# A change to a kernel

A Trainium2 kernel in raw Bass. Each change is traced through the code before it is run; then its result is given, and at the end why.

## The inputs

From the reference program:

~~~python
D_MODEL = 1024
BATCH = 1
SEQ = 512
DEPTH = 2
N_MIXERS = 2
EPS = 1e-6
LRU_WIDTH = 1280
LRU_BLOCKS = 10
LRU_BLOCK_W = LRU_WIDTH // LRU_BLOCKS
LRU_CONV = 4
LRU_C = 8.0
N_HEADS = 16
HEAD_DIM = 64
N_KV = 4
GROUP = N_HEADS // N_KV
N_BRANCH = 3
CMP_BLOCK = 32
CMP_STRIDE = 16
CMP_HIDDEN = 256
SEL_BLOCK = 64
N_SELECT = 8
WINDOW = 512
Q_BLOCK = 64
FORCED_BONUS = 1e4
NEG = -1e30
Q_COLS = N_HEADS * HEAD_DIM
KV_COLS = 2 * N_KV * HEAD_DIM
NSA_IN = Q_COLS + N_BRANCH * KV_COLS + N_BRANCH * N_HEADS
D_FF = 3072
FFN_CONV = 3
GRID_W = 64
Q_BLOCK_2 = 128
N_BRANCHES = 4
BRANCH_WIDTH = 256
A_Q_HEADS = 4
A_KV_HEADS = 2
A_HEAD_DIM = 64
ROPE_THETA = 10000.0
SSM_HEADS = 4
SSM_HEAD_DIM = 64
SSM_GROUPS = 2
SSM_STATE = 128
SSM_CONV = 5
SSM_CHUNK = 128
DIFF_HEADS = 4
DIFF_QK_DIM = 32
DIFF_V_DIM = 64
REL_BUCKETS = 32
REL_MAX_DIST = 128
SGU_GROUPS = 4
SGU_GROUP_DIM = 64
SGU_CHUNK = 128
N_EXPERTS = 16
EC_CAPACITY = 2
D_FF_EXPERT = 1024
PLE_DIM = 256
IN_WIDTH = sum(IN_SIZES)
def setup_inputs(seed=0):
    out = dict(first_inputs(seed))
    for name, value in second_inputs(seed + 1).items():
        if name != "x":
            out[name + "_2"] = value
    return out
def setup_inputs(seed=0):
    import zlib
    import numpy as np
    out = dict(_drawn_inputs(seed))
    spreads = {}
    factors = {'nsa_cmp_b1': 4.101,
     'g_qnorm_2': 8.0,
     'g_knorm_2': 8.0,
     'conv_b_2': 2.722,
     'd_skip_2': 4.017,
     'lambda_q2_2': 3.868,
     'lambda_k2_2': 5.006,
     'g_sgu_2': 2.762,
     'b_spatial_2': 2.82,
     'g_ple_2': 4.461}
    for name, (base, spread) in spreads.items():
        noise = np.random.default_rng([zlib.crc32(name.encode()), seed]).standard_normal(out[name].shape)
        drawn = base * np.exp(spread * noise) if base else spread * noise
        out[name] = __import__('jax').numpy.asarray(drawn.astype(out[name].dtype))
    for name, factor in factors.items():
        out[name] = (out[name] * factor).astype(out[name].dtype)
    return out
~~~

## The kernel

This version passes the check below. Parts that the changes do not touch are left out, as marked.

~~~python
from contextlib import ExitStack, contextmanager
import numpy as np
import concourse.bass as bass
from concourse import mybir
F32 = mybir.dt.float32
U32 = mybir.dt.uint32
F32R = mybir.dt.float32r
ALU = mybir.AluOpType
ACT = mybir.ActivationFunctionType
X = mybir.AxisListType.X
P = 128
TOK = 512
TT = TOK // P
D = 1024
KD = D // P
EPS = 1e-6
# ... lines 17 to 21 left out
FF = 3072
FF_N = FF // P
FF_K = 3
HEADS, KV, GROUP, HD = 16, 4, 4, 64
CMP, STRIDE, CMP_HID = 32, 16, 256
# ... lines 27 to 30 left out
NB = 4
SSM_H, SSM_K = 4, 5
DIFF_D = 32
BUCKETS = 32
# ... lines 35 to 41 left out
SPAN = TOK + 3 * P
def param_columns():
# ... lines 44 to 51 left out
    at, out = 0, {}
# ... lines 53 to 55 left out
    return out, at
def const_tables():
    p = np.arange(P)[:, None]
    eye = np.eye(P)
    tables = {
# ... lines 61 to 66 stand in the diff
        "tok": np.tile(np.arange(TOK, dtype=float), (P, 1)),
        "tok_p": np.arange(P)[:, None] + P * np.arange(TT)[None, :],
# ... lines 69 to 89 left out
    at, cols, parts = 0, {}, []
# ... lines 91 to 108 left out
        self.source, self.first, self.slots, self.width = source, first, slots, width
        self.units = source.shape[0]
        self.before = None
# ... lines 112 to 131 left out
def build(nc, io):
# ... lines 133 to 137 left out
    def sbuf(name, shape, dt=F32, parts=False):
# ... lines 139 to 141 left out
        return whole.enter_context(nc.sbuf_tensor(name, shape, dt))
    XT = sbuf("XT", [P, KD, TOK])
    HT = sbuf("HT", [P, KD, TOK], parts=True)
# ... lines 145 to 149 left out
    SM = sbuf("SM", [P, 512])
    PS = whole.enter_context(nc.psum_tensor("PS", [P, 8, TOK], F32))
    def par(name, i=0, n=1):
        at, _ = pcol[name]
        return PAR[:, bass.ds(at + i, n)]
    def cst(name, a=0, n=None):
        at, w = ccol[name]
        n = w - a if n is None else n
        return CST[:, at + a:at + a + n]
    def ar(chunk, n=1):
        return AR[:, chunk * TOK:(chunk + n) * TOK]
    def wk(chunk, n=1):
        return WK[:, chunk * TOK:(chunk + n) * TOK]
    def arc(chunk):
        return AR[:, bass.ds(chunk * TOK, TOK)]
    def bank(b, a=0, n=TOK):
        return PS[:, b, a:a + n]
# ... lines 167 to 171 left out
    def stage(names):
        names = names.split()
        stack = ExitStack()
        last["n"] += 1
        sems = [stack.enter_context(nc.semaphore(f"st{last['n']}_{n}")) for n in names]
        s = dict(zip(names, sems))
        with nc.Block() as block:
            old = last["sems"]
            if old:
                @block.gpsimd
                def _(pool):
                    for x in old:
                        pool.sem_clear(x)
            yield block, s
        if last["stack"]:
            last["stack"].close()
        last["sems"], last["stack"] = sems, stack
    def slot(w, j):
        return RING[:, w.first + j, 0:w.width]
    def prefetch(sp, w):
        w.before = [fills[w.first + j] for j in range(w.slots)]
        for j in range(w.slots):
            sp.dma_start(slot(w, j), w.source[j]).then_inc(filled[w.first + j], 16)
            fills[w.first + j] += 16 * (w.units // w.slots)
    def stream(sp, w, used):
        with sp.Fori(1, w.units // w.slots) as i:
            for j in range(w.slots):
                sp.wait_ge(used, (i - 1) * w.slots + j + 1)
                sp.dma_start(slot(w, j), w.source[bass.ds(i * w.slots + j, 1)].rearrange("a p n -> p (a n)")
# ... lines 201 to 241 stand in the diff
        return nc.scalar.activation(r(out), x, ACT.Copy)
    def low_part(out, x, high):
        return nc.vector.tensor_tensor(r(out), x, r(high).bitcast(F32), ALU.subtract)
    def three(out, w_high, w_low, x_high, x_low, start, stop):
        nc.tensor.matmul(out, r(w_high), r(x_high), start=start, stop=False)
        nc.tensor.matmul(out, r(w_high), r(x_low), start=False, stop=False)
        return nc.tensor.matmul(out, r(w_low), r(x_high), start=False, stop=stop)
    def split_weights(pool, s, w, high, used, width=None):
        width = w.width if width is None else width
        def trip(i):
            for j in range(w.slots):
                arrived(pool, w, j, i)
                u = i * w.slots + j
                if not isinstance(i, int) or u >= 2:
                    pool.wait_ge(used, u - 1)
                h, x = high[j % 2][:, 0:width], slot(w, j)[:, 0:width]
                parts = lambda ap: ap.rearrange("p (k m) -> p k m", m=P)
                ones = cst("ones").unsqueeze(1).to_broadcast([P, width // P, P])
                nc.gpsimd.tensor_tensor(parts(r(h)), parts(x), ones, ALU.mult).then_inc(s["w_high"], 1)
                pool.wait_ge(s["w_high"], u + 1)
                nc.gpsimd.tensor_tensor(r(x), x, r(h).bitcast(F32), ALU.subtract).then_inc(s["w_split"], 1)
# ... lines 263 to 265 left out
    def weight_high(act, s, w, u, j, trip, high, used, width=None):
        width = w.width if width is None else width
        arrived(act, w, j, trip)
        if not isinstance(u, int) or u >= 2:
            act.wait_ge(used, u - 1)
        high_part(high[j % 2][:, 0:width], slot(w, j)[:, 0:width]).then_inc(s["w_high"], 1)
    def weight_low(dve, s, w, u, j, high, width=None):
        width = w.width if width is None else width
        dve.wait_ge(s["w_high"], u + 1)
        x = slot(w, j)[:, 0:width]
        low_part(x, x, high[j % 2][:, 0:width]).then_inc(s["w_split"], 1)
    def in_unit(w, j, b, high, xs, k0=0, ready=None):
        for k, (x_high, x_low) in enumerate(xs):
            if ready:
                ready(k)
# ... lines 281 to 291 stand in the diff
                    following(sp)
                stream(sp, w, s["used"])
# ... lines 294 to 303 left out
            def _(pe):
                def unit(i, j, u):
                    first, final = isinstance(i, int) and u == 0, isinstance(i, int) and u == w.units - 1
                    pe.wait_ge(s["lows"], 2 * u + 2)
                    for m in range(KD):
                        at = slice(m * P, (m + 1) * P)
                        mm = three(bank(m), WH[j % 2][:, at], slot(w, j)[:, at], XH[j % 2], src(u), first, final)
                        if final:
                            mm.then_inc(s["banked"], 1)
# ... lines 313 to 318 stand in the diff
                    arrived(act, w, j, i)
                    if not isinstance(i, int) or u >= 2:
                        act.wait_ge(s["used"], u - 1)
# ... lines 322 to 327 stand in the diff
                    dve.wait_ge(s["highs"], 2 * u + 2)
                    low_part(src(u), src(u), XH[j % 2]).then_inc(s["lows"], 1)
                    low_part(slot(w, j), slot(w, j), WH[j % 2]).then_inc(s["lows"], 1)
                unit_loop(dve, unit)
                for m in range(KD):
                    dve.wait_ge(s["banked"], m + 1)
                    nc.vector.tensor_tensor(XT[:, m], XT[:, m], bank(m), ALU.add).then_inc(s["added"], 1)
# ... lines 335 to 338 left out
    with stage("x par const") as (block, s):
        @block.sync
        def _(sp):
            sp.dma_start(XT[:, :, :], io["xT"].rearrange("p (k t) -> p k t", k=KD)).then_inc(s["x"], 16)
            sp.dma_start(PAR[:, :], io["params"]).then_inc(s["par"], 16)
# ... lines 344 to 346 left out
            sp.wait_ge(s["par"], 16)
# ... lines 348 to 363 left out
    WH = [wk(13, 2), wk(15, 2)]
    XH, XL = [wk(k) for k in range(KD)], [HT[:, k] for k in range(KD)]
# ... lines 366 to 391 left out
                pe.sem_inc(s["used"], 2)
# ... lines 393 to 489 left out
    def ffn(l, following):
        AB = [WK[:, 10 * TOK + j * 516:10 * TOK + j * 516 + TOK + FF_K - 1] for j in range(2)]
        CV = [wk(13 + j) for j in range(2)]
        WH = [wk(15, 2), wk(17, 2)]
        XH, XL = [wk(k) for k in range(KD)], [HT[:, k] for k in range(KD)]
        w = ff_in[l]
        with stage("used a_copied conv gelu gated b_free dve_step padded" + NORM + SPLIT) as (block, s):
            @block.sync
            def _(sp):
                prefetch(sp, ff_out[l])
# ... lines 500 to 518 stand in the diff
                def unit(i, j, final=False):
                    n = i * 2 + j
                    act.wait_ge(s["used"], 2 * n + 1)
                    nc.scalar.activation(AB[j][:, FF_K - 1:], bank(j), ACT.Copy).then_inc(s["a_copied"], 1)
                    if not final:
                        weight_high(act, s, w, 2 * n + 2, 2 - 2 * j, i + j, WH, s["used"])
                    act.wait_ge(s["conv"], n + 1)
                    nc.scalar.activation(CV[j], CV[j], ACT.Gelu_apprx_tanh,
                                         bias=par("ffn_cb", l * FF_N + n)).then_inc(s["gelu"], 1)
                    if not final:
                        weight_high(act, s, w, 2 * n + 3, 3 - 2 * j, i + j, WH, s["used"])
# ... lines 530 to 535 left out
            def _(dve):
                v = nc.vector
                dve.sem_inc(s["b_free"], 2)
# ... lines 539 to 546 stand in the diff
                    dve.wait_ge(s["a_copied"], n + 1)
                    step(v.tensor_scalar(CV[j], AB[j][:, 0:TOK], cw(0), None, ALU.mult))
                    step(v.scalar_tensor_tensor(out=CV[j], in0=AB[j][:, 1:1 + TOK], scalar=cw(1), in1=CV[j],
                                                op0=ALU.mult, op1=ALU.add))
                    v.scalar_tensor_tensor(out=CV[j], in0=AB[j][:, 2:2 + TOK], scalar=cw(2), in1=CV[j],
                                           op0=ALU.mult, op1=ALU.add).then_inc(s["conv"], 1)
                    if not final:
                        weight_low(dve, s, w, 2 * n + 2, 2 - 2 * j, WH)
                    dve.wait_ge(s["gelu"], n + 1)
                    dve.wait_ge(s["used"], 2 * n + 2)
                    v.tensor_tensor(arc(n), CV[j], bank(2 + j), ALU.mult).then_inc(s["gated"], 1)
                    if not final:
                        weight_low(dve, s, w, 2 * n + 3, 3 - 2 * j, WH)
                    dve.wait_ge(s["gated"], n + 1)
                    dve.sem_inc(s["b_free"], 1)
# ... lines 562 to 567 left out
    nsa_in = Weights(io["nsa_in"], 0, 4, D)
# ... lines 569 to 657 left out
    WH = [ar(20, 2), ar(22, 2)]
    XH, XL = [wk(k) for k in range(KD)], [wk(12 + k) for k in range(KD)]
    with stage("in_proj free v_in g_w w2 gate_in v_out gates gates_seen" + NORM + SPLIT) as (block, s):
        @block.sync
        def _(sp):
            prefetch(sp, nsa_v)
            sp.dma_start(WG, io["nsa_gate"]).then_inc(s["g_w"], 16)
            sp.dma_start(W2, io["nsa_w2"]).then_inc(s["w2"], 16)
            stream(sp, nsa_in, s["in_proj"])
# ... lines 667 to 680 stand in the diff
                    for k in range(KD):
                        mm = nc.tensor.matmul(bank(4 + u, t * P, P), HT[:, k, t * P:(t + 1) * P],
                                              slot(nsa_v, u)[:, k * P:(k + 1) * P], start=(k == 0), stop=(k == KD - 1))
                mm.then_inc(s["v_in"], 1)
            pe.wait_ge(s["g_w"], 16)
            pe.wait_ge(s["free"], 17)
            for t in range(TT):
                for k in range(KD):
                    mm = nc.tensor.matmul(bank(0, t * 48, 48), HT[:, k, t * P:(t + 1) * P], WG[:, k * 48:(k + 1) * 48],
                                          start=(k == 0), stop=(k == KD - 1))
            mm.then_inc(s["gate_in"], 1)
# ... lines 692 to 698 stand in the diff
                act.wait_ge(s["in_proj"], n + 1)
                nc.scalar.activation(arc(n), bank(n % 4), ACT.Copy, scale=-HD ** -0.5 if n < 8 else 1.0).then_inc(s["free"], 1)
                if n + 2 < 16:
                    weight_high(act, s, nsa_in, n + 2, (n + 2) % 4, (n + 2) // 4, WH, s["in_proj"])
            act.wait_ge(s["gate_in"], 1)
            nc.scalar.activation(GT, bank(0, 0, TT * 48).rearrange("p (t c) -> p t c", t=TT),
# ... lines 705 to 712 stand in the diff
                nc.vector.tensor_copy(VT[:, :, u * P:(u + 1) * P],
                                      bank(4 + u).rearrange("p (t c) -> p t c", t=TT)).then_inc(s["v_out"], 1)
# ... lines 715 to 724 left out
    with stage("used blocks hidden turned act_in padded k_in v_in k_out v_out") as (block, s):
# ... lines 726 to 731 left out
        def _(dve):
            for v in range(2):
                for h in range(2):
                    for q in range(2):
                        rows = slice(64 * q, 64 * q + 64)
                        for a in range(2):
                            for odd in range(2):
                                src = ar(8 + 2 * v + h)[rows].rearrange("p (c l o) -> p o l c", l=STRIDE // 2, o=2)
                                at, _ = pcol["cmp_pos"]
                                first = at + v * CMP + a * STRIDE
# ... lines 742 to 803 left out
    with stage("scored maxed exped weighed turned copied summed_v biased o_copied dve_step") as (block, s):
# ... lines 805 to 844 left out
                        mm = nc.tensor.transpose(bank(6, m * P, P), SB[n % 3][:, m, 0:P], cst("ident"))
                    else:
                        for kb in range(t + 1):
                            mm = nc.tensor.transpose(bank(6 + m, kb * P, P), SB[n % 3][:, m, kb * P:(kb + 1) * P], cst("ident"))
# ... lines 849 to 915 left out
        def _(dve):
# ... lines 917 to 940 left out
            def weigh(n):
                c, compressed, t, br = place(n)
                dve.wait_ge(s["exped"], counted(n))
                if compressed:
                    first = 2 * GROUP * (c // GROUP) + c % GROUP
# ... lines 946 to 982 left out
    def head_norm_act(act, s, n, src):
        nc.scalar.activation(wk(10), src, ACT.Square).then_inc(s["hn_squared"], 1)
        act.wait_ge(s["hn_mean"], n + 1)
        nc.scalar.activation(wk(11), wk(11), ACT.Sqrt).then_inc(s["hn_root"], 1)
    def head_norm_dve(dve, s, step, n, b, out, src, gain):
        dve.wait_ge(s["hn_summed"], n + 1)
        nc.vector.tensor_scalar(wk(11), bank(b), 1.0 / 64, EPS, ALU.mult, ALU.add).then_inc(s["hn_mean"], 1)
# ... lines 990 to 993 left out
    def mix_project(l):
        w, wv = mix_in[l], mix_v[l]
        WH = [RING[:, 7, 0:D], wk(10, 2)]
        XH, XL = [wk(k) for k in range(KD)], [wk(12 + k) for k in range(KD)]
        with stage("used_v in_proj free dt_w rest_in v_in v_out dt_out" + NORM + SPLIT) as (block, s):
            @block.sync
            def _(sp):
                prefetch(sp, wv)
                sp.dma_start(WDT, io["mix_dt"][l]).then_inc(s["dt_w"], 16)
                stream(sp, w, s["in_proj"])
                stream(sp, wv, s["used_v"])
# ... lines 1005 to 1017 stand in the diff
                    mm = nc.tensor.matmul(bank(0), slot(wv, 0)[:, k * P:(k + 1) * P], HT[:, k],
# ... lines 1019 to 1038 left out
            def _(act):
                act.sem_inc(s["free"], 4)
# ... lines 1041 to 1043 left out
                for n in range(16):
                    act.wait_ge(s["in_proj"], n + 1)
                    nc.scalar.activation(arc(n), bank(n % 4), ACT.Copy).then_inc(s["free"], 1)
                    if n + 2 < 16:
                        weight_high(act, s, w, n + 2, (n + 2) % 4, (n + 2) // 4, WH, s["in_proj"])
                act.wait_ge(s["rest_in"], 1)
                nc.scalar.activation(ar(DU + 1), bank(0), ACT.Copy).then_inc(s["dt_out"], 1)
                act.wait_ge(s["rest_in"], 2)
# ... lines 1052 to 1059 stand in the diff
                    nc.vector.tensor_copy(VM[:, :, u * P:(u + 1) * P],
                                          bank((4, 5, 6, 7, 1)[u]).rearrange("p (t c) -> p t c", t=TT)).then_inc(s["v_out"], 1)
# ... lines 1062 to 1092 left out
                act.sem_inc(s["copied"], COPIED)
# ... lines 1094 to 1180 left out
                        mm = nc.tensor.transpose(bank(0, (w * TT + t) * 8, 8), rows[:, t * P:(t + 1) * P], cst("ident")[0:8, 0:8])
# ... lines 1182 to 1185 left out
                        mm = nc.tensor.transpose(bank(1 + c, t * P, P), ar(SX + c)[:, t * P:(t + 1) * P], cst("ident"))
# ... lines 1187 to 1223 left out
                    mm = nc.tensor.matmul(bank(0), cst("ones"), wk(2 + c), start=(c == 0), stop=(c == 1))
# ... lines 1225 to 1286 left out
                v.tensor_scalar(wk(4), bank(0), 1.0 / BW, EPS, ALU.mult, ALU.add).then_inc(s["mean"], 1)
# ... lines 1288 to 1292 left out
    BIAS = ar(7, 7).rearrange("p (h m) -> p h m", h=4)
# ... lines 1294 to 1322 left out
                nc.tensor.matmul(bank(7, 0, 2), cst("ones")[0:DIFF_D], LAM[0:DIFF_D, 0:2], start=True, stop=True).then_inc(s["lam_in"], 1)
# ... lines 1324 to 1333 left out
                act.sem_inc(s["copied"], COPIED)
# ... lines 1335 to 1379 left out
                v.tensor_scalar(SM[:, 112:116], SM[:, 112:116], 1.0 / BW, EPS, ALU.mult, ALU.add).then_inc(s["mean"], 1)
# ... lines 1381 to 1390 left out
                    v.tensor_tensor(wk(BR + 6 + c), ar(DU + c), bank(c), ALU.mult).then_inc(s["done"], 1)
# ... lines 1392 to 1401 left out
                        mm = nc.tensor.matmul(out, cst("ones")[0:1, 0:64], BSP[:, g * P:(g + 1) * P], start=False, stop=True)
                mm.then_inc(s["mixed"], 1)
    def merge(l):
        w = branch[l]
        SG, PR = [wk(j) for j in range(4)], [wk(4 + j) for j in range(4)]
        WH = [RING[:, 6], RING[:, 7]]
        X = [HT[:, k] for k in range(KD)] + [wk(BR + k) for k in range(2 * NB)]
        XH = [ar(8 + k) for k in range(KD + 2 * NB)]
        with stage("gates_in gates free dve_step" + SPLIT) as (block, s):
# ... lines 1411 to 1426 left out
            def _(act):
# ... lines 1428 to 1432 left out
                def unit(i, j, ahead=True):
                    n = i * NB + j
                    act.wait_ge(s["gates_in"], n + 1)
                    if ahead:
                        weight_high(act, s, w, n + 2, (j + 2) % NB, i + (j + 2) // NB, WH, s["gates_in"])
                    act.wait_ge(s["free"], n + 1)
                    nc.scalar.activation(SG[j], bank(j), ACT.Sigmoid).then_inc(s["gates"], 1)
# ... lines 1440 to 1445 left out
            def _(dve):
                v = nc.vector
                dve.sem_inc(s["free"], NB)
# ... lines 1449 to 1455 left out
                def unit(i, j, ahead=True):
                    n = i * NB + j
                    if ahead:
                        weight_low(dve, s, w, n + 2, (j + 2) % NB, WH)
                    dve.wait_ge(s["gates"], n + 1)
                    v.tensor_tensor(PR[j], SG[j], bank(4 + j), ALU.mult).then_inc(s["free"], 1)
                    dve.wait_ge(s["free"], n + 1 + NB)
                    if j:
                        step(v.tensor_tensor(PR[0] if j < NB - 1 else arc(i), PR[0], PR[j], ALU.add))
# ... lines 1465 to 1478 left out
    def route(l, pw):
# ... lines 1480 to 1484 left out
        VALS, IDF = wk(19)[0:EXPERTS, 0:CAP], wk(19)[0:EXPERTS, CAP:2 * CAP]
        IDX = wk(19)[0:EXPERTS, 2 * CAP:3 * CAP].bitcast(U32)
        with stage("w_in logits act_exp aff_t tok_t tok_out aff_ready picked sel_in sel_out rows_in hots dve_step" + NORM) as (block, s):
            @block.sync
            def _(sp):
# ... lines 1490 to 1492 left out
                prefetch(sp, ple_w[l])
# ... lines 1494 to 1500 stand in the diff
                    for k in range(KD):
                        mm = nc.tensor.matmul(bank(0, t * EXPERTS, EXPERTS), HT[:, k, t * P:(t + 1) * P],
# ... lines 1503 to 1510 left out
                            mm = nc.tensor.transpose(bank(2 + n % 4, k * P, P), HT[:, 4 * half + k, t * P:(t + 1) * P], cst("ident"))
# ... lines 1512 to 1514 left out
                    mm = nc.tensor.transpose(bank(1, t * P, P)[0:EXPERTS], AF3[:, t], cst("ident"))
# ... lines 1516 to 1522 left out
                for e in range(EXPERTS):
                    mm = nc.tensor.matmul(bank(e // 8, (e % 8) * CAP, CAP), cst("ident")[0:EXPERTS, e:e + 1].to_broadcast([EXPERTS, P]),
                                          IDF, start=True, stop=True)
# ... lines 1526 to 1532 stand in the diff
                for t in range(TT):
                    act.wait_ge(s["dve_step"], 1)
                    nc.scalar.activation(AF3[:, t], bank(0, t * EXPERTS, EXPERTS), ACT.Exp, bias=MX[:, t:t + 1],
                                         accum_out=SU[:, t:t + 1]).then_inc(s["act_exp"], 1)
            @block.vector
            def _(dve):
# ... lines 1539 to 1552 left out
                for r in range(CAP // 8):
                    best, at = VALS[:, r * 8:(r + 1) * 8], IDX[:, r * 8:(r + 1) * 8]
# ... lines 1555 to 1564 left out
    def experts(l):
        PAIRS = EXPERTS // 2
        UN = 3 * KD
        before = 16 * UN // MOE_R * PAIRS * l
# ... lines 1569 to 1575 left out
        with stage("used x_in x_out silu hidden turned h_out y_out combs back added") as (block, s):
# ... lines 1577 to 1588 left out
            def _(pe):
# ... lines 1590 to 1613 left out
                def pair(i, parity, first=False, final=False):
                    pe.wait_ge(s["x_out"], i + 1)
                    for k in range(KD):
                        matrix_step(i, 0, 0, XE[parity], k)
                        if not first and k >= 2:
                            back_step(i - 1, k - 2)
                    for k in range(KD):
                        matrix_step(i, KD, 2, XE[parity], k)
                        if not first and k < 2:
                            back_step(i - 1, KD - 2 + k)
                        if not final and k >= 2 and k < 7:
                            if k == 2:
                                pe.wait_ge(s["silu"], i + 1)
                            token_step(i + 1, k - 2)
                    if not final:
                        token_step(i + 1, 5)
                        token_step(i + 1, 6)
                    if not first:
                        pe.wait_ge(s["added"], i * KD)
                    for k in range(KD):
                        pe.wait_ge(s["hidden"], i * 2 + k // 4 + 1)
                        mm = nc.tensor.transpose(bank(6 + k // 4, (k % 4) * P, P), HID[:, k // 4, (k % 4) * P:(k % 4 + 1) * P],
                                                 cst("ident"))
                    mm.then_inc(s["turned"], 1)
                    if not final:
                        token_step(i + 1, 7)
                    pe.wait_ge(s["h_out"], i + 1)
                    for k in range(KD):
                        matrix_step(i, 2 * KD, 4, HI, k)
# ... lines 1643 to 1652 left out
            def _(act):
# ... lines 1654 to 1657 left out
                def pair(i, parity, final=False):
                    act.wait_ge(s["used"], i * UN + KD)
                    nc.scalar.activation(SG, PS[:, 0:2], ACT.Silu).then_inc(s["silu"], 1)
                    act.wait_ge(s["turned"], i + 1)
                    nc.scalar.activation(wk(16, 2), PS[:, 6:8].rearrange("p b n -> p (b n)"), ACT.Copy).then_inc(s["h_out"], 1)
                    if not final:
                        taken(i + 1, 1 - parity)
                    act.wait_ge(s["used"], i * UN + UN)
                    nc.scalar.activation(YS, PS[:, 4:6], ACT.Copy).then_inc(s["y_out"], 1)
# ... lines 1667 to 1673 left out
            def _(dve):
# ... lines 1675 to 1678 left out
                        v.tensor_tensor(XT[:, k], XT[:, k], bank(6 + k % 2), ALU.add).then_inc(s["added"], 1)
                def pair(i, first=False):
                    if not first:
                        add_back(i - 1)
                    v.tensor_scalar(CM, cst("tok"), SM[:, bass.ds(i, 1)], SM[:, bass.ds(i + 8, 1)], ALU.is_equal,
                                    ALU.mult).then_inc(s["combs"], 1)
                    dve.wait_ge(s["silu"], i + 1)
                    dve.wait_ge(s["used"], i * UN + 2 * KD)
                    for half in range(2):
                        v.tensor_tensor(HID[:, half], SG[:, half], bank(2 + half), ALU.mult).then_inc(s["hidden"], 1)
# ... lines 1689 to 1692 left out
    def embed(l, following):
        w = ple_w[l]
        SG, PR, PE_ = [wk(10 + j) for j in range(4)], [wk(14 + j) for j in range(4)], wk(18, 2)
        WH = [AR[:, b * SLOT_W:(b + 1) * SLOT_W] for b in range(2)]
        XH, XL = [wk(k) for k in range(KD)], [HT[:, k] for k in range(KD)]
        PH, PL = [ar(8 + k) for k in range(2)], [PE_[:, k * TOK:(k + 1) * TOK] for k in range(2)]
        with stage("p_in p_high p_low gates_in gates free products added" + NORM + SPLIT) as (block, s):
            @block.sync
            def _(sp):
                sp.dma_start(PE_, io["pT"][l]).then_inc(s["p_in"], 16)
                if following:
                    following(sp)
                stream(sp, w, s["gates_in"])
# ... lines 1706 to 1720 stand in the diff
                weight_high(act, s, w, 1, 1, 0, WH, s["gates_in"])
                split_act(act, s, XH)
                act.wait_ge(s["p_in"], 16)
                for k in range(2):
                    high_part(PH[k], PL[k]).then_inc(s["p_high"], 1)
                for n in range(KD):
                    act.wait_ge(s["gates_in"], n + 1)
                    if n + 2 < KD:
                        weight_high(act, s, w, n + 2, (n + 2) % 4, (n + 2) // 4, WH, s["gates_in"])
                    act.wait_ge(s["free"], n + 1)
                    nc.scalar.activation(SG[n % 4], bank(n % 4), ACT.Sigmoid).then_inc(s["gates"], 1)
            @block.vector
# ... lines 1733 to 1740 stand in the diff
                for n in range(KD):
                    if n + 2 < KD:
                        weight_low(dve, s, w, n + 2, (n + 2) % 4, WH)
                    dve.wait_ge(s["gates"], n + 1)
                    v.tensor_tensor(PR[n % 4], SG[n % 4], bank(4 + n % 4), ALU.mult).then_inc(s["free"], 1)
                    dve.wait_ge(s["free"], n + 5)
                    v.tensor_tensor(XT[:, n], XT[:, n], PR[n % 4], ALU.add).then_inc(s["added"], 1)
    windows = bass.AP(tensor=rows_dram.tensor, offset=0, ap=[[1, P], [2 * TOK, 4], [1, SPAN]])
    HALF = SPAN // 2
    HOT, ROWS2 = HT[0:BUCKETS, 0:2], HT[0:4, 2:4]
    with stage("hot rows copied rows_stored shifted flipped out_copied stored" + NORM) as (block, s):
        @block.sync
        def _(sp):
            sp.dma_start(HOT, io["hot"].rearrange("p (b n) -> p b n", b=2)).then_inc(s["hot"], 16)
            sp.wait_ge(s["copied"], 1)
            sp.dma_start(rows_dram.rearrange("p (b n) -> p b n", b=2), ROWS2).then_inc(s["rows_stored"], 16)
            sp.wait_ge(s["rows_stored"], 16)
            sp.dma_start(BIAS, windows).then_inc(s["shifted"], 16)
            sp.wait_ge(s["out_copied"], 8)
            sp.dma_start(bias_dram, wk(10, 7)).then_inc(s["stored"], 16)
            sp.wait_ge(s["stored"], 16)
        @block.tensor
        def _(pe):
            pe.wait_ge(s["hot"], 16)
# ... lines 1765 to 1771 stand in the diff
                if n >= 7:
                    pe.wait_ge(s["out_copied"], n - 6)
                nc.tensor.matmul(bank(n % 7, 0, HALF), cst("flip"), ar(7, 7)[:, n * HALF:(n + 1) * HALF],
# ... lines 1775 to 1781 stand in the diff
            nc.vector.tensor_copy(ROWS2, PS[0:4, 0:2]).then_inc(s["copied"], 1)
            norm_dve(dve, s, "final1_g", 0, XT)
            for n in range(8):
                dve.wait_ge(s["flipped"], n + 1)
                nc.vector.tensor_copy(wk(10, 7)[:, n * HALF:(n + 1) * HALF], bank(n % 7, 0, HALF)).then_inc(s["out_copied"], 1)
    for l in range(LAYERS):
        mix_project(l)
        grouped(l)
        ssm_prepare(l)
        ssm_scan(l)
# ... lines 1792 to 1798 left out
    with stage("stored" + NORM) as (block, s):
# ... lines 1800 to 1809 left out
        def _(sp):
            sp.wait_ge(s["normed"], KD)
# ... lines 1812 to 1822 left out
def lay_out(a):
# ... lines 1824 to 1836 left out
    par = np.zeros((P, n), np.float32)
    def put(name, value, rows=P):
        at, w = cols[name]
# ... lines 1840 to 1897 left out
    for at, name in enumerate(("w_exp_gate_2", "w_exp_up_2", "w_exp_down_2")):
# ... lines 1899 to 1928 left out
def kernel(**inputs):
# ... lines 1930 to 1933 left out
    io = {name: nc.dram_tensor(name, a.shape, mybir.dt.from_np(a.dtype), kind="ExternalInput").ap()
          for name, a in arrays.items()}
    io["out"] = nc.dram_tensor("out", (P, KD * TOK), F32, kind="ExternalOutput").ap()
# ... lines 1937 to 1939 left out
~~~

## The check

Each version is built for the chip and then run in the instruction-level simulator with its race detector on. The run must end, and the outputs must be finite and agree with the reference within bounds. A version can fail by a data race, a semaphore race, a deadlock, NaN or inf, wrong values, a read of memory that it has not written, or a refusal by the build. The simulator fills memory that was never written with NaN and refuses most reads of bytes that still belong to an earlier tile.

## Change 1, to the kernel above

~~~diff
--- before.py
+++ after.py
@@ -61,6 +61,7 @@
         "ident": eye,
         "flip": eye[::-1],
         "ones": np.ones((P, P)),
+        "eps": np.full((P, 1), EPS),
         "ones64": (p // 64 == np.arange(P)[None, :] // 64).astype(float),
         "dist": np.arange(SPAN)[None, :] - 3 * P - p,
         "slope": np.tile(-2.0 ** (-8.0 * np.arange(1, HEADS + 1) / HEADS), (P, 1)),
@@ -201,41 +202,54 @@
                              ).then_inc(filled[w.first + j], 16)
     def arrived(pe, w, j, i=0):
         pe.wait_ge(filled[w.first + j], w.before[j] + 16 * (i + 1))
-    NORM = " squared summed mean deviation inverse normed"
+    NORM = " squared summed deviation inverse diagonal spread normed"
     SPLIT = " x_high x_low w_high w_split"
+    STD, INV = SM[:, 456:460], SM[:, 460:464]
     def split_act(act, s, highs):
         for k in range(KD):
             act.wait_ge(s["normed"], k + 1)
             high_part(highs[k], HT[:, k]).then_inc(s["x_high"], 1)
-    def norm_act(act, s, while_summed=None):
-        for k in range(KD):
-            nc.scalar.activation(wk(k), XT[:, k], ACT.Square).then_inc(s["squared"], 1)
+    def token_sums(b, k, square):
+        for t in range(TT):
+            mm = nc.tensor.matmul(bank(b, t, 1), square[:, t * P:(t + 1) * P], cst("ones", 0, 1),
+                                  start=(k == 0 and t == 0), stop=(k == KD - 1), skip_group_check=True)
+        return mm
+    def norm_act(act, s, while_summed=None, early=False):
+        if not early:
+            for k in range(KD):
+                nc.scalar.activation(wk(k), XT[:, k], ACT.Square).then_inc(s["squared"], 1)
         if while_summed:
             while_summed()
-        act.wait_ge(s["mean"], 1)
-        nc.scalar.activation(wk(9), wk(8), ACT.Sqrt).then_inc(s["deviation"], 1)
-    def norm_pe(pe, s):
+        if not early:
+            act.wait_ge(s["summed"], 1)
+        nc.scalar.activation(STD, bank(0 if early else 7, 0, TT), ACT.Sqrt, bias=cst("eps"), scale=1.0 / D
+                             ).then_inc(s["deviation"], 1)
+    def norm_pe(pe, s, early=False):
+        if not early:
+            for k in range(KD):
+                pe.wait_ge(s["squared"], k + 1)
+                mm = token_sums(7, k, wk(k))
+            mm.then_inc(s["summed"], 1)
+        pe.wait_ge(s["diagonal"], 1)
+        nc.tensor.matmul(bank(6), cst("ones"), wk(8), start=True, stop=True).then_inc(s["spread"], 1)
+    def norm_dve(dve, s, gain, at=0, out=HT, highs=None, lows=None, first=None, second=None):
+        dve.wait_ge(s["deviation"], 1)
+        nc.vector.reciprocal(INV, STD).then_inc(s["inverse"], 1)
+        dve.wait_ge(s["inverse"], 1)
+        nc.vector.tensor_tensor(wk(8).rearrange("p (t c) -> p t c", t=TT), cst("ident").unsqueeze(1).to_broadcast([P, TT, P]),
+                                INV.unsqueeze(2).to_broadcast([P, TT, P]), ALU.mult).then_inc(s["diagonal"], 1)
+        if first:
+            first()
+        dve.wait_ge(s["spread"], 1)
         for k in range(KD):
-            pe.wait_ge(s["squared"], k + 1)
-            mm = nc.tensor.matmul(bank(7), cst("ones"), wk(k), start=(k == 0), stop=(k == KD - 1))
-        mm.then_inc(s["summed"], 1)
-    def norm_dve(dve, s, gain, at=0, out=HT, highs=None, lows=None, while_root=None):
-        dve.wait_ge(s["summed"], 1)
-        nc.vector.tensor_scalar(wk(8), bank(7), 1.0 / D, EPS, ALU.mult, ALU.add).then_inc(s["mean"], 1)
-        if while_root:
-            while_root()
-        dve.wait_ge(s["deviation"], 1)
-        nc.vector.reciprocal(wk(9), wk(9)).then_inc(s["inverse"], 1)
-        dve.wait_ge(s["inverse"], 1)
-        for k in range(KD):
-            nc.vector.scalar_tensor_tensor(out=out[:, k], in0=XT[:, k], scalar=par(gain, at + k), in1=wk(9),
+            nc.vector.scalar_tensor_tensor(out=out[:, k], in0=XT[:, k], scalar=par(gain, at + k), in1=bank(6),
                                            op0=ALU.mult, op1=ALU.mult).then_inc(s["normed"], 1)
-            if highs and k:
-                dve.wait_ge(s["x_high"], k)
-                low_part(lows[k - 1], HT[:, k - 1], highs[k - 1]).then_inc(s["x_low"], 1)
+        if second:
+            second()
         if highs:
-            dve.wait_ge(s["x_high"], KD)
-            low_part(lows[KD - 1], HT[:, KD - 1], highs[KD - 1]).then_inc(s["x_low"], 1)
+            for k in range(KD):
+                dve.wait_ge(s["x_high"], k + 1)
+                low_part(lows[k], HT[:, k], highs[k]).then_inc(s["x_low"], 1)
     def r(ap):
         return bass.AP(tensor=rounded[ap.tensor.name], offset=ap.offset, ap=ap.ap)
     def high_part(out, x):
@@ -281,11 +295,30 @@
             at = slice((k0 + k) * P, (k0 + k + 1) * P)
             mm = three(bank(b), high[j % 2][:, at], slot(w, j)[:, at], x_high, x_low, k == 0, k == len(xs) - 1)
         return mm
+    def first_units(pe, s, w, high, banks, highs, lows):
+        for u in range(2):
+            pe.wait_ge(s["w_split"], u + 1)
+            for k in range(KD):
+                if u == 0:
+                    pe.wait_ge(s["x_high"], k + 1)
+                at = slice(k * P, (k + 1) * P)
+                nc.tensor.matmul(bank(banks[u]), r(high[u][:, at]), r(highs[k]), start=(k == 0), stop=False)
+                nc.tensor.matmul(bank(banks[u]), r(slot(w, u)[:, at]), r(highs[k]), start=False, stop=False)
+        done = []
+        for u in range(2):
+            for k in range(KD):
+                if u == 0:
+                    pe.wait_ge(s["x_low"], k + 1)
+                at = slice(k * P, (k + 1) * P)
+                mm = nc.tensor.matmul(bank(banks[u]), r(high[u][:, at]), r(lows[k]), start=False, stop=(k == KD - 1))
+            done.append(mm)
+        return done
     def out_stage(w, src, following):
         trips = w.units // w.slots
         WH = [wk(2 * b, 2) for b in range(2)]
         XH = [wk(4 + b) for b in range(2)]
-        with stage("used highs lows banked added") as (block, s):
+        SQ = [wk(8 + m) for m in range(KD)]
+        with stage("used highs lows banked added squared summed") as (block, s):
             @block.sync
             def _(sp):
                 if following:
@@ -313,6 +346,10 @@
                     if not final:
                         mm.then_inc(s["used"], 1)
                 unit_loop(pe, unit)
+                for m in range(KD):
+                    pe.wait_ge(s["squared"], m + 1)
+                    mm = token_sums(0, m, SQ[m])
+                mm.then_inc(s["summed"], 1)
             @block.scalar
             def _(act):
                 def unit(i, j, u):
@@ -322,6 +359,9 @@
                     high_part(XH[j % 2], src(u)).then_inc(s["highs"], 1)
                     high_part(WH[j % 2], slot(w, j)).then_inc(s["highs"], 1)
                 unit_loop(act, unit)
+                for m in range(KD):
+                    act.wait_ge(s["added"], m + 1)
+                    nc.scalar.activation(SQ[m], XT[:, m], ACT.Square).then_inc(s["squared"], 1)
             @block.vector
             def _(dve):
                 def unit(i, j, u):
@@ -500,19 +540,23 @@
                 stream(sp, w, s["used"])
             @block.tensor
             def _(pe):
-                norm_pe(pe, s)
-                with pe.Fori(0, FF_N // 2) as i:
+                norm_pe(pe, s, early=True)
+                def pair(i, j):
+                    n = i * 2 + j
+                    pe.wait_ge(s["w_split"], 2 * n + 1)
+                    pe.wait_ge(s["b_free"], n + 1)
+                    in_unit(w, 2 * j, j, WH, list(zip(XH, XL))).then_inc(s["used"], 1)
+                    pe.wait_ge(s["w_split"], 2 * n + 2)
+                    in_unit(w, 2 * j + 1, 2 + j, WH, list(zip(XH, XL))).then_inc(s["used"], 1)
+                for mm in first_units(pe, s, w, WH, (0, 2), XH, XL):
+                    mm.then_inc(s["used"], 1)
+                pair(0, 1)
+                with pe.Fori(1, FF_N // 2) as i:
                     for j in range(2):
-                        n = i * 2 + j
-                        pe.wait_ge(s["w_split"], 2 * n + 1)
-                        pe.wait_ge(s["b_free"], n + 1)
-                        in_unit(w, 2 * j, j, WH, list(zip(XH, XL)), 0,
-                                None if j else lambda k: pe.wait_ge(s["x_low"], k + 1)).then_inc(s["used"], 1)
-                        pe.wait_ge(s["w_split"], 2 * n + 2)
-                        in_unit(w, 2 * j + 1, 2 + j, WH, list(zip(XH, XL))).then_inc(s["used"], 1)
+                        pair(i, j)
             @block.scalar
             def _(act):
-                norm_act(act, s, lambda: weight_high(act, s, w, 0, 0, 0, WH, s["used"]))
+                norm_act(act, s, lambda: weight_high(act, s, w, 0, 0, 0, WH, s["used"]), early=True)
                 weight_high(act, s, w, 1, 1, 0, WH, s["used"])
                 split_act(act, s, XH)
                 act.wait_ge(s["padded"], 2)
@@ -539,8 +583,8 @@
                 step = Steps(dve, s["dve_step"])
                 for j in range(2):
                     v.memset(AB[j][:, 0:FF_K - 1], 0.0).then_inc(s["padded"], 1)
-                norm_dve(dve, s, "ffn_g", l * KD, highs=XH, lows=XL, while_root=lambda: weight_low(dve, s, w, 0, 0, WH))
-                weight_low(dve, s, w, 1, 1, WH)
+                norm_dve(dve, s, "ffn_g", l * KD, highs=XH, lows=XL, first=lambda: weight_low(dve, s, w, 0, 0, WH),
+                         second=lambda: weight_low(dve, s, w, 1, 1, WH))
                 def unit(i, j, final=False):
                     n = i * 2 + j
                     cw = lambda k: par("ffn_cw", (l * FF_N + n) * FF_K + k)
@@ -667,14 +711,19 @@
             sp.wait_ge(s["w2"], 16)
         @block.tensor
         def _(pe):
-            norm_pe(pe, s)
-            with pe.Fori(0, 4) as i:
+            norm_pe(pe, s, early=True)
+            def unit(i, j):
+                n = i * 4 + j
+                pe.wait_ge(s["w_split"], n + 1)
+                pe.wait_ge(s["free"], n + 1)
+                in_unit(nsa_in, j, j, WH, list(zip(XH, XL))).then_inc(s["in_proj"], 1)
+            for mm in first_units(pe, s, nsa_in, WH, (0, 1), XH, XL):
+                mm.then_inc(s["in_proj"], 1)
+            unit(0, 2)
+            unit(0, 3)
+            with pe.Fori(1, 4) as i:
                 for j in range(4):
-                    n = i * 4 + j
-                    pe.wait_ge(s["w_split"], n + 1)
-                    pe.wait_ge(s["free"], n + 1)
-                    in_unit(nsa_in, j, j, WH, list(zip(XH, XL)), 0,
-                            None if j else lambda k: pe.wait_ge(s["x_low"], k + 1)).then_inc(s["in_proj"], 1)
+                    unit(i, j)
             for u in range(4):
                 arrived(pe, nsa_v, u)
                 for t in range(TT):
@@ -692,7 +741,7 @@
         @block.scalar
         def _(act):
             act.sem_inc(s["free"], 4)
-            norm_act(act, s, lambda: weight_high(act, s, nsa_in, 0, 0, 0, WH, s["in_proj"]))
+            norm_act(act, s, lambda: weight_high(act, s, nsa_in, 0, 0, 0, WH, s["in_proj"]), early=True)
             weight_high(act, s, nsa_in, 1, 1, 0, WH, s["in_proj"])
             split_act(act, s, XH)
             for n in range(16):
@@ -705,8 +754,9 @@
                                  ACT.Sigmoid).then_inc(s["gates"], 1)
         @block.vector
         def _(dve):
-            norm_dve(dve, s, "nsa_g", highs=XH, lows=XL, while_root=lambda: weight_low(dve, s, nsa_in, 0, 0, WH))
-            for u in range(1, 16):
+            norm_dve(dve, s, "nsa_g", highs=XH, lows=XL, first=lambda: weight_low(dve, s, nsa_in, 0, 0, WH),
+                     second=lambda: weight_low(dve, s, nsa_in, 1, 1, WH))
+            for u in range(2, 16):
                 weight_low(dve, s, nsa_in, u, u % 4, WH)
             for u in range(4):
                 dve.wait_ge(s["v_in"], u + 1)
@@ -1005,13 +1055,18 @@
             @block.tensor
             def _(pe):
                 norm_pe(pe, s)
-                with pe.Fori(0, 4) as i:
+                def unit(i, j):
+                    n = i * 4 + j
+                    pe.wait_ge(s["w_split"], n + 1)
+                    pe.wait_ge(s["free"], n + 1)
+                    in_unit(w, j, j, WH, list(zip(XH, XL))).then_inc(s["in_proj"], 1)
+                for mm in first_units(pe, s, w, WH, (0, 1), XH, XL):
+                    mm.then_inc(s["in_proj"], 1)
+                unit(0, 2)
+                unit(0, 3)
+                with pe.Fori(1, 4) as i:
                     for j in range(4):
-                        n = i * 4 + j
-                        pe.wait_ge(s["w_split"], n + 1)
-                        pe.wait_ge(s["free"], n + 1)
-                        in_unit(w, j, j, WH, list(zip(XH, XL)), 0,
-                                None if j else lambda k: pe.wait_ge(s["x_low"], k + 1)).then_inc(s["in_proj"], 1)
+                        unit(i, j)
                 pe.wait_ge(s["free"], 20)
                 arrived(pe, wv, 0)
                 for k in range(KD):
@@ -1052,8 +1107,9 @@
                 nc.scalar.activation(DT, bank(2)[0:8], ACT.Copy).then_inc(s["dt_out"], 1)
             @block.vector
             def _(dve):
-                norm_dve(dve, s, "mix_g", l * KD, highs=XH, lows=XL, while_root=lambda: weight_low(dve, s, w, 0, 0, WH))
-                for u in range(1, 16):
+                norm_dve(dve, s, "mix_g", l * KD, highs=XH, lows=XL, first=lambda: weight_low(dve, s, w, 0, 0, WH),
+                         second=lambda: weight_low(dve, s, w, 1, 1, WH))
+                for u in range(2, 16):
                     weight_low(dve, s, w, u, u % 4, WH)
                 for u in range(5):
                     dve.wait_ge(s["v_in"], u + 1)
@@ -1494,7 +1550,7 @@
                 sp.wait_ge(s["w_in"], 16)
             @block.tensor
             def _(pe):
-                norm_pe(pe, s)
+                norm_pe(pe, s, early=True)
                 pe.wait_ge(s["normed"], KD)
                 pe.wait_ge(s["w_in"], 16)
                 for t in range(TT):
@@ -1526,7 +1582,7 @@
                 mm.then_inc(s["rows_in"], 1)
             @block.scalar
             def _(act):
-                norm_act(act, s)
+                norm_act(act, s, early=True)
                 for n in range(8):
                     act.wait_ge(s["tok_t"], n + 1)
                     nc.scalar.activation(HN[:, n // 2, (n % 2) * TOK:(n % 2 + 1) * TOK], bank(2 + n % 4), ACT.Copy).then_inc(s["tok_out"], 1)
@@ -1706,15 +1762,15 @@
             @block.tensor
             def _(pe):
                 norm_pe(pe, s)
-                with pe.Fori(0, KD // 4) as i:
-                    for j in range(4):
-                        n = i * 4 + j
+                first_units(pe, s, w, WH, (0, 1), XH, XL)
+                pe.wait_ge(s["p_low"], 2)
+                for n in range(KD):
+                    j = n % 4
+                    if n >= 2:
                         pe.wait_ge(s["w_split"], n + 1)
                         pe.wait_ge(s["free"], n + 1)
-                        in_unit(w, j, j, WH, list(zip(XH, XL)), 0,
-                                None if j else lambda k: pe.wait_ge(s["x_low"], k + 1))
-                        pe.wait_ge(s["p_low"], 2)
-                        in_unit(w, j, 4 + j, WH, list(zip(PH, PL)), KD).then_inc(s["gates_in"], 1)
+                        in_unit(w, j, j, WH, list(zip(XH, XL)))
+                    in_unit(w, j, 4 + j, WH, list(zip(PH, PL)), KD).then_inc(s["gates_in"], 1)
             @block.scalar
             def _(act):
                 norm_act(act, s, lambda: weight_high(act, s, w, 0, 0, 0, WH, s["gates_in"]))
@@ -1733,8 +1789,8 @@
             def _(dve):
                 v = nc.vector
                 dve.sem_inc(s["free"], 4)
-                norm_dve(dve, s, "ple_g", l * KD, highs=XH, lows=XL, while_root=lambda: weight_low(dve, s, w, 0, 0, WH))
-                weight_low(dve, s, w, 1, 1, WH)
+                norm_dve(dve, s, "ple_g", l * KD, highs=XH, lows=XL, first=lambda: weight_low(dve, s, w, 0, 0, WH),
+                         second=lambda: weight_low(dve, s, w, 1, 1, WH))
                 for k in range(2):
                     dve.wait_ge(s["p_high"], k + 1)
                     low_part(PL[k], PL[k], PH[k]).then_inc(s["p_low"], 1)
@@ -1765,7 +1821,7 @@
             for b in range(2):
                 mm = nc.tensor.matmul(bank(b)[0:4], par("rel_bias", 0, 4)[0:BUCKETS], HOT[:, b], start=True, stop=True)
             mm.then_inc(s["rows"], 1)
-            norm_pe(pe, s)
+            norm_pe(pe, s, early=True)
             pe.wait_ge(s["shifted"], 16)
             pe.wait_ge(s["copied"], 1)
             for n in range(8):
@@ -1775,7 +1831,7 @@
                                  start=True, stop=True).then_inc(s["flipped"], 1)
         @block.scalar
         def _(act):
-            norm_act(act, s)
+            norm_act(act, s, early=True)
         @block.vector
         def _(dve):
             dve.wait_ge(s["rows"], 1)
~~~

### Trace

1. The hunks in order.
- Constants: adds an "eps" column of 1e-6.
- Norm helpers: NORM loses "mean" and gains "diagonal" and "spread". `STD` is SM 456:460 and `INV` is SM 460:464. Token sums go to bank 7, or stand in bank 0 if `early`. The diagonal goes to wk(8) and the spread to bank 6. The `while_root` hook becomes `first` and `second`.
- `first_units`: two weight units, high terms first and low terms after.
- `out_stage`: SQ is wk(8)..wk(15); after the adds, sums go to bank 0 columns 0..3. Adds semaphores squared and summed.
- ffn: early norm, banks 0 and 2, `pair(0, 1)` peeled, loop from 1.
- nsa and mix_project: banks 0 and 1, units 2 and 3 peeled, DVE loop from 2. nsa is early, mix is not.
- route: early.
- embed: not early, Python loop over 8 units.
- The "hot rows" stage: early on PE and ACT; the rows matmuls in banks 0 and 1 and the flips in `bank(n % 7)` stay.

2. Are the token sums computed correctly? Each matmul has the square's [128,128] token block stationary and ones [128,1] moving, so the output is [128 tokens, 1] in column t. Only k=0, t=0 has `start`. The Trainium skill's PSUM page says that `first_mm` clears the bits of the whole bank on the written quadrants. Columns 1..3 at k=0 therefore find clear bits and overwrite, and k=1..7 accumulate. The single flag is the form that the page asks for.

3. Does the spread equal the old inverse? `wk(8)` holds ident times INV[p,t] at column t*128+c, so ones.T @ wk(8) gives INV of token t*128+c on all partitions. Sqrt has scale 1/1024 and bias EPS, as the old mean did. The normalising op reads XT from SBUF and bank 6 from PSUM, one PSUM tensor. The broadcast operands of the diagonal are both in SBUF. Writers precede readers through deviation, inverse, diagonal and spread.

4. `out_stage`: does PE overwrite bank 0 while DVE still adds from it? ACT squares XT[0] only after `act.wait_ge(s["added"], m + 1)`, and PE starts after `pe.wait_ge(s["squared"], m + 1)`. added=1 means DVE finished bank 0. SQ (wk 8..15) does not overlap WH (wk 0..3) or XH (wk 4,5), which the last matmuls may still be reading. Closed by the added wait.

5. ffn: semaphore counts. PE's first two incs on used are units 0 and 1 in banks 0 and 2. ACT's n=0 waits used 1, and its `weight_high` for unit 2 waits used 1 too. `pair(0, 1)` has n=1: w_split 3 and 4, b_free 2 (initially 2). Loop i=1, j=0: n=2, w_split 5, b_free 3. Last trip i=11, j=1: n=23, w_split 48. The counts match 48 units.

6. Could `first_units` deadlock? It needs w_split 1 and 2, x_high 1..8 and then x_low 1..8. DVE gives split 1 in `first`, then normed 1..8, then split 2 in `second`, then the lows. ACT issues weight_high 0, sqrt, weight_high 1, then `split_act`. No engine waits for `used` at u<2, so w_high 2 arrives. The PE's spread matmul waits for diagonal, issued before `first`. No cycle.

7. ffn bank 0: ACT reads the sums there, and `first_units` writes it. PE waits x_high 1, which follows normed 1, which follows spread, diagonal and deviation. The read is finished. The same chain covers nsa and route.

8. nsa and mix: units 0 and 1 skip the free wait, whose initial 4 made it trivial. `unit(0, 2)` waits w_split 3 and free 3; loop i=1, j=0 has n=4, split 5, free 5. Last n=15, split 16. DVE's `range(2, 16)` follows `second`, which did u=1. Consistent.

9. embed: for n=0 and 1 the token part is in banks 0 and 1 and the p part in banks 4 and 5, with gates_in 1 and 2. n=2 writes bank 6, the spread. PE has by then waited x_low 8, and DVE issues the lows after all its normed ops, whose completion x_high 8 implies. Bank 7 at n=3 was read by ACT before deviation. Both closed.

10. The "hot rows" stage: who touches bank 0? PE runs `pe.wait_ge(s["hot"], 16)`, then for b=0 `nc.tensor.matmul(bank(b)[0:4], ...)`, which writes bank 0, partitions 0..3, all 512 columns. The text between the wait and the loop is complete. ACT runs `norm_act(act, s, early=True)`: with no `while_summed`, and the summed wait skipped, its first instruction is Sqrt over `bank(0, 0, TT)`, partitions 0..127, columns 0..3. Is there any edge between them? "hot" is incremented by an SP DMA that waits for nothing of ACT's. ACT waits for nothing of PE's. Before the change ACT read wk(8) after `mean`, and the sums were in bank 7, so bank 0 was free for the rows.

11. Does the stage boundary help? It orders the earlier `out_stage` sums before both accesses, not the two accesses between themselves. They share bytes: partitions 0..3, columns 0..3. The Trainium skill's PSUM page says that a TensorE write and a ScalarE read of one bank and quadrant need a semaphore between them. If PE comes first, four tokens' sums are lost as well. This is a data race.

12. The same stage, bank 6. PE writes the spread and DVE reads it in eight normed ops. PE then waits `shifted` 16 and `copied` 1, and flips n=0..7 into `bank(n % 7)`. n=6 writes bank 6; its only guard, `if n >= 7`, does not apply. DVE increments copied before `norm_dve`, and shifted follows the DMAs, so neither implies normed 8. This is a second unordered pair, later than the first.

13. The SM columns 456:464 against other users, and the last stage's norm call, lie partly in lines left out; nothing printed decides them.

14. Weighing: step 10 is met first within that stage and is unordered on every schedule, since no semaphore joins PE's rows matmul and ACT's Sqrt. Step 12 backs it up. The loop counts and the other early stages close. A race detector should report PE against ACT on PSUM bank 0 in the hot-rows stage; wrong values would be only its consequence. The forecast is a data race.

Verdict before the run: it fails with a data race (chance of passing: 4 in 100).

### Result

The version failed with a data race.

~~~text
PsumBankConflict: PSUM bank conflict (core 0): PE WRITE(PS) and the earlier Activation READ(PS) both use PSUM bank 0, partitions 0-31, and nothing orders them: the earlier instruction is Activation instruction #727 and engine PE is only synchronized with Activation instructions through #726.
Prior Instruction I-7915 : ACT Activation out=[dt.float32@SM_set+456:[[512, 128], [1, 4]]] in=[dt.float32@PS_set:[[4096, 128], [1, 4]], dt.float32@CST_set+384:[[4505, 128], [1, 1]], 0.0009765625, 0] func=ActivationFunctionType.Sqrt  update:S[st12_deviation]++1
Current Instruction I-7898 :  PE Matmult wait:S[st12_hot]>=16 out=[dt.float32@PS_set:[[4096, 4], [1, 512]]] in=[dt.float32@HT_set:[[4096, 32], [1, 512]], dt.float32@PAR_set+1046:[[1050, 32], [1, 4]]] start_tensor_calc=True stop_tensor_calc=True tile_size=(32, 32) tile_position=(0, 0) 
~~~

## Trying a fix

Steps 10 and 11 found this: Activation instruction #727, I-7915, is the Sqrt over bank 0; PE's I-7898 is the b=0 rows matmul, waiting only for `hot`. The rows need banks without sums. Step 12's pair on bank 6 needs a wait for `normed` before flip n=6.

~~~diff
--- before.py
+++ after.py
@@ -1820,5 +1820,5 @@
             pe.wait_ge(s["hot"], 16)
             for b in range(2):
-                mm = nc.tensor.matmul(bank(b)[0:4], par("rel_bias", 0, 4)[0:BUCKETS], HOT[:, b], start=True, stop=True)
+                mm = nc.tensor.matmul(bank(1 + b)[0:4], par("rel_bias", 0, 4)[0:BUCKETS], HOT[:, b], start=True, stop=True)
             mm.then_inc(s["rows"], 1)
             norm_pe(pe, s, early=True)
@@ -1828,4 +1828,6 @@
                 if n >= 7:
                     pe.wait_ge(s["out_copied"], n - 6)
+                if n == 6:
+                    pe.wait_ge(s["normed"], KD)
                 nc.tensor.matmul(bank(n % 7, 0, HALF), cst("flip"), ar(7, 7)[:, n * HALF:(n + 1) * HALF],
                                  start=True, stop=True).then_inc(s["flipped"], 1)
@@ -1836,5 +1838,5 @@
         def _(dve):
             dve.wait_ge(s["rows"], 1)
-            nc.vector.tensor_copy(ROWS2, PS[0:4, 0:2]).then_inc(s["copied"], 1)
+            nc.vector.tensor_copy(ROWS2, PS[0:4, 1:3]).then_inc(s["copied"], 1)
             norm_dve(dve, s, "final1_g", 0, XT)
             for n in range(8):
~~~

The rows use banks 1 and 2, which flips reuse only after `copied`. Flip 0 enters bank 0 after `diagonal`, hence after `deviation` and the Sqrt. Flip 6 waits for all eight `normed` increments, none of which needs a flip, so no cycle arises. The remaining risk is a second fault in later stages: the SM columns 456 to 463, SQ over live WK chunks, or left-out norm calls. That risk is moderate. Chance of passing: 82 in 100.

The patched version passed the check.

The run confirms that the patched version, not run on a chip, builds and passes with both edits together. It shows no conflict at bank 6 by itself, so the `normed` wait is not proven alone. Moving the rows cures the bank 0 fault and keeps them unordered against the Sqrt. The wait closes step 12's pair; it gives up only flip 6 running during the normed operations. The early norms stay. For the SM columns, SQ over the WK chunks and the left-out norm calls, only the pass in the simulator speaks, since the deciding lines are not all printed.

## Why change 1 failed

The Trainium skill's PSUM page gives the rule: two engines on one bank and quadrant need ordering. Before the change the norm summed in bank 7 and ACT read `wk(8)`, so the norm did not touch bank 0, which the b=0 rows matmul writes.

A chip is exposed: that page measures a collision error and wrong data, and a PE write that lands first destroys sixteen tokens' sums (partitions 0-3 in each of columns 0-3).

The trace in hindsight. Step 10 decided it, with the right pair, bank and bytes, and step 11 rightly denied that the stage boundary helps. The message confirms this pair only.

Step 12's second pair has no edge in the printed waits between DVE's reads of the spread and flip n=6. The patched version adds one, but no run shows a conflict there.

Step 11 miscounts: column t of partition p holds token t*128+p, so the shared partitions 0..3 and columns 0..3 hold sixteen tokens' sums, not four.

Step 13 rested on left-out lines. Steps 4 to 9 agree with the passing run as far as the simulator goes.

To carry over. When a value is left in a PSUM bank for the next stage to read, list every other access to that bank and its quadrants, up to the end of the stage that reads the value, and find what orders it against the read. A write over the value's own bytes must come after the read. Do the same for a bank that a helper newly keeps live.
